# A change to a kernel

A Trainium2 kernel in raw Bass. Each change is traced through the code before it is run; then its result is given, and at the end why.

## The inputs

From the reference program:

~~~python
D_MODEL = 1024
BATCH = 1
SEQ = 256
DEPTH = 1
HEAD_DIM = 64
DIL_GROUPS = ((128, 1), (512, 4), (2048, 16))
DIL_HEADS_PER_GROUP = 4
DIL_HEADS = DIL_HEADS_PER_GROUP * len(DIL_GROUPS)
DIL_OUT = DIL_HEADS_PER_GROUP * HEAD_DIM
SB_HEADS = 8
SB_OUT = SB_HEADS * HEAD_DIM
ROPE_THETA = 500000.0
ROPE_DIMS = HEAD_DIM // 4
Q_BLOCK = 128
N_EXPERTS = 32
TOP_K = 4
D_EXPERT = D_MODEL
SWIGLU_ALPHA = 1.702
SWIGLU_LIMIT = 7.0
MOE_BLOCK = 256
NORM_EPS = 1e-6
NEG_INF = -1e30
IN_COLS = 3 * DIL_HEADS * HEAD_DIM + 3 * SB_HEADS * HEAD_DIM + 2 * D_MODEL
kernel_name = "hybrid_dilated_stickbreaking_moe_layer"
_drawn_inputs = setup_inputs
def setup_inputs(seed: int = 0) -> dict:
    key = jax.random.key(seed)
    ks = jax.random.split(key, 24)
    def normal(k, shape, scale):
        return jax.random.normal(k, shape, jnp.float32) * scale
    L, D, E, F = DEPTH, D_MODEL, N_EXPERTS, D_EXPERT
    positions = (jnp.arange(SEQ, dtype=jnp.int32)[None, :]
                 + jax.random.randint(ks[2], (BATCH, 1), 0, 4096, dtype=jnp.int32))
    return {
        "x": normal(ks[0], (BATCH, SEQ, D), 1.0),
        "c": normal(ks[1], (BATCH, D), 1.0),
        "positions": positions,
        "ada_w": normal(ks[3], (L, D, 6 * D), D ** -0.5),
        "ada_b": normal(ks[4], (L, 6 * D), 0.01),
        "norm_mix_pre": 1.0 + normal(ks[5], (L, D), 0.05),
        "norm_mix_post": 1.0 + normal(ks[6], (L, D), 0.05),
        "norm_ffn_pre": 1.0 + normal(ks[7], (L, D), 0.05),
        "norm_ffn_post": 1.0 + normal(ks[8], (L, D), 0.05),
        "w_in": normal(ks[9], (L, D, IN_COLS), D ** -0.5),
        "w_branch_a": normal(ks[10], (L, DIL_OUT, D), DIL_OUT ** -0.5),
        "w_branch_b": normal(ks[11], (L, SB_OUT, D), SB_OUT ** -0.5),
        "w_out": normal(ks[12], (L, D, D), D ** -0.5),
        "w_router": normal(ks[13], (L, D, E), D ** -0.5),
        "b_router": normal(ks[14], (L, E), 0.01),
        "w_up": normal(ks[15], (L, E, D, 2 * F), D ** -0.5),
        "b_up": normal(ks[16], (L, E, 2 * F), 0.01),
        "w_down": normal(ks[17], (L, E, F, D), F ** -0.5),
        "b_down": normal(ks[18], (L, E, D), 0.01),
    }
def setup_inputs(seed=0):
    import zlib
    import numpy as np
    out = dict(_drawn_inputs(seed))
    spreads = {}
    factors = {'b_up': 8.0, 'b_down': 8.0}
    for name, (base, spread) in spreads.items():
        noise = np.random.default_rng([zlib.crc32(name.encode()), seed]).standard_normal(out[name].shape)
        drawn = base * np.exp(spread * noise) if base else spread * noise
        out[name] = __import__('jax').numpy.asarray(drawn.astype(out[name].dtype))
    for name, factor in factors.items():
        out[name] = (out[name] * factor).astype(out[name].dtype)
    return out
~~~

## The kernel

This version passes the check below. Parts that the changes do not touch are left out, as marked.

~~~python
from contextlib import ExitStack
import numpy as np
import concourse.bass as bass
from concourse import mybir
ALU = mybir.AluOpType
ACT = mybir.ActivationFunctionType
F32 = mybir.dt.float32
I32 = mybir.dt.int32
AX_X = mybir.AxisListType.X
ds = bass.ds
P = 128
D = 1024
KT = D // P
T = 256
TT = T // P
HD = 64
NG, SLOTS = 3, 4
DIL_W = NG * SLOTS * HD
# ... lines 19 to 24 left out
GB = GA + D
HALF = 8
E = 32
# ... lines 28 to 32 left out
SCALE = HD ** -0.5
NEG = -1e30
CW = 512
RING = 6
PASSES = [[(4, 0)], [(2, 0)], [(1, 0)], [(1, 0), (4, 128)], [(1, 0), (2, 128)], [(1, 0), (1, 128)]]
# ... lines 38 to 51 stand in the diff
def constants():
    i = np.arange(P)
    c = np.zeros((P, C_W), np.float32)
    c[:, C_ID:C_ID + P] = np.eye(P)
    c[:, C_ONE:C_ONE + P] = 1.0
    c[:, C_LE:C_LE + P] = i[:, None] <= i[None, :]
    c[:, C_GE:C_GE + P] = i[:, None] >= i[None, :]
    c[:, C_ST:C_ST + P] = i[:, None] < i[None, :]
    c[:, C_NG:C_NG + P] = np.where(i[:, None] < i[None, :], 0.0, NEG)
    c[:, C_IOTA:C_IOTA + T] = np.arange(T)[None, :]
    at = C_MASK
    for tt in range(TT):
        for window, dil in ((128, 1), (512, 4), (2048, 16)):
            dist = (tt * P + i)[:, None] - np.arange((tt + 1) * P)[None, :]
            ok = (dist >= 0) & (dist <= window) & (dist % dil == 0)
            c[:, at:at + dist.shape[1]] = np.where(ok, 0.0, NEG)
            at += dist.shape[1]
    freq = (500000.0 ** (-(np.arange(HALF, dtype=np.float32) * 2.0 / (2 * HALF)))).astype(np.float32)
    c[:, C_FREQ:C_FREQ + HALF] = freq[None, :]
    c[:, C_EPS] = EPS
# ... lines 72 to 77 stand in the diff
    b = np.float32(np.round((2 * np.pi - float(a)) * 2.0 ** 20) / 2.0 ** 20)
    return float(a), float(b), float(np.float32(2 * np.pi - float(a) - float(b)))
class Units:
    def __init__(self, full, free):
        self.full, self.free, self.count, self.place = full, free, [0] * 8, {}
    def add(self, name, bank):
        self.place[name] = (bank, self.count[bank])
        self.count[bank] += 1
    def bank(self, name):
        return self.place[name][0]
    def wait_free(self, eng, name):
        b, n = self.place[name]
        if not isinstance(n, int) or n > 0:
            eng.wait_ge(self.free[b], n)
    def wait_full(self, eng, name):
        b, n = self.place[name]
        eng.wait_ge(self.full[b], n + 1)
    def wait_read(self, eng, name):
        b, n = self.place[name]
        eng.wait_ge(self.free[b], n + 1)
def layer_kernel(nc, a, out):
    ctx = ExitStack()
    with ctx:
# ... lines 101 to 105 left out
        cst = sb("cst", C_W)
        x_res = sb("x_res", TT * D)
        xn = sb("xn", TT * D)
        hT = sb("hT", KT * T)
# ... lines 110 to 112 left out
        grow = sb("grow", D)
        b_down_sb = sb("b_down_sb", D, rows=E)
        bup = sb("bup", CW)
        silu_rep = sb("silu_rep", KT * 32)
        w_router_sb = sb("w_router_sb", KT * E)
        cols = sb("cols", R_N)
        mod = sb("mod", 48)
        small = sb("small", 96)
# ... lines 121 to 123 left out
        b_router_sb = sb("b_router_sb", E, rows=1)
        cls_i = sb("cls_i", E + 1, I32)
        ident = cst[:, C_ID:C_ID + P]
        ones = cst[:, C_ONE:C_ONE + P]
        tri_le = cst[:, C_LE:C_LE + P]
# ... lines 129 to 133 left out
        def chunk(g, width=CW, kt=KT):
            return slot(g)[:, 0:kt * width].rearrange("p (k n) -> p k n", k=kt)
        x3 = x_res[:, :].rearrange("p (t d) -> p t d", t=TT)
        xn3 = xn[:, :].rearrange("p (t d) -> p t d", t=TT)
        hT3 = hT[:, :].rearrange("p (k t) -> p k t", k=KT)
        def region(at, shape):
            n = int(np.prod(shape))
            v = arena[:, at:at + n]
            if len(shape) == 2:
                v = v.rearrange("p (x y) -> p x y", x=shape[0])
            elif len(shape) == 3:
                v = v.rearrange("p (x y z) -> p x y z", x=shape[0], y=shape[1])
            return v
# ... lines 147 to 150 left out
        gates = region(10752, (16, T))
        sbw = region(10752, (10, TRI))
        prob = xn[:, 0:NG * P + NG * T]
        probT = region(8704, (NG, TRI))
        merged = region(0, (KT, T))
        brw = region(2048, (4, T))
        h2 = region(0, (TT, D))
        XT = region(2048, (KT, T))
        hid = region(4096, (2, 4 * CW // 2))
        hidT = region(6144, (2, D))
        Y = region(8192, (2, D))
        S = region(10240, (TT, T))
        Sg = region(10752, (2, TT * P))
        GT = region(11264, (2, T))
        GTg = {4: hT[:, 0:4 * T].rearrange("p (g t) -> p g t", g=4),
               2: hT[:, 4 * T:6 * T].rearrange("p (g t) -> p g t", g=2)}
        xw = region(11776, (8, T))
        pick = yaT[:, :].rearrange("p (c m) -> p c m", c=4)
        lg = region(13824, (8, TT * E))
        posm = region(14336, (TT, E + 1))
        gate = region(14336 + 2 * (E + 1), (TT, E + 1))
# ... lines 172 to 177 stand in the diff
        diag2 = region(2048, (D,))
        psum = ctx.enter_context(nc.psum_tensor("psum", [P, 8 * 512], F32))
        ps = [psum[:, b * 512:(b + 1) * 512] for b in range(8)]
        bank_full = [sem(f"bank_full{b}") for b in range(8)]
        bank_free = [sem(f"bank_free{b}") for b in range(8)]
        slot_full = [sem(f"slot_full{s}") for s in range(RING)]
        ld_cst, ld_rows, ld_x, ld_pos, ld_small = map(sem, (
            "ld_cst", "ld_rows", "ld_x", "ld_pos", "ld_small"))
# ... lines 186 to 191 left out
        dl_p, sig_ready, merged_ready, diag_ready, x1_ready = map(sem, (
            "dl_p", "sig_ready", "merged_ready", "diag_ready", "x1_ready"))
        x1n_ready, sel_ready, lexp_ready, lmax_ready, gate_ready = map(sem, (
            "x1n_ready", "sel_ready", "lexp_ready", "lmax_ready", "gate_ready"))
# ... lines 196 to 199 left out
        rms_ready, sq_ready = map(sem, (
            "rms_ready", "sq_ready"))
# ... lines 202 to 204 left out
        part_full, part_read, gt_zero = sem("part_full"), sem("part_read"), sem("gt_zero")
# ... lines 206 to 209 left out
        def add_chunk(name, src, kt=KT, width=CW):
            where[name] = len(front)
            front.append((src.rearrange("(k p) n -> p k n", p=P), kt, width))
        ada = a["ada_w"][0]
        w_in = a["w_in"][0]
        for m in range(4):
            add_chunk(f"ada{m}", ada[:, m * CW:(m + 1) * CW])
        for name, c0 in (("sbq", QB), ("sbk", KB), ("sbv", VB), ("qk0", 0), ("qk1", CW), ("qk2", 2 * CW), ("va0", VA)):
            add_chunk(name, w_in[:, c0:c0 + CW])
        add_chunk("va1", w_in[:, VA + CW:VA + DIL_W], KT, DIL_W - CW)
        for m in range(4):
# ... lines 221 to 230 stand in the diff
        un = Units(bank_full, bank_free)
        un.add("rows", 7)
        for q in range(4):
            un.add(f"hT{q}", q)
        for m in range(4):
            un.add(f"ar{m}", 4 + m % 2)
        un.add("ada_a", 7)
        rot = []
        for n in ("sbq0", "sbq1", "sbk0", "sbk1", "sbv0", "sbv1", "qk00", "qk01", "qk10", "qk11", "qk20", "qk21",
# ... lines 240 to 247 left out
        for i in range(SLOTS):
# ... lines 249 to 251 left out
            for g in range(NG):
# ... lines 253 to 258 left out
        for m in range(4, 10):
            un.add(f"ar{m}", 4 + m % 2)
        un.add("ada_b", 6)
        un.add("grow1a", 6)
        un.add("grow1b", 7)
        for dh in range(2):
            for tt in range(TT):
# ... lines 266 to 279 stand in the diff
            un.add(f"acc{b}", b)
        released = {}
        for name, unit in [(f"ada{m}", f"ar{m}") for m in range(12)] + [("sbq", "sbq1"), ("sbk", "sbk1"),
                           ("sbv", "sbv1"), ("qk0", "qk01"), ("qk1", "qk11"), ("qk2", "qk21"), ("va0", "va01"),
                           ("va1", "va1"), ("gate0", "g1"), ("gate1", "g3"), ("gate2", "g5"), ("gate3", "g7"),
                           ("wa", "br7"), ("wb", "br7"), ("wo0", "y10"), ("wo1", "y11")]:
            b, n = un.place[unit]
            released[name] = (bank_full[b], n + 1)
# ... lines 288 to 309 left out
        @block.sync
        def _(sp):
            rows = small_rows
            for r, name, count in ((R_C, "c", KT), (R_ADAB, "ada_b", 48), (R_G, "norm_mix_pre", KT),
# ... lines 314 to 320 stand in the diff
                    sp.wait_ge(*released[names[g - RING]])
                sp.dma_start(chunk(g, width, kt), src).then_inc(slot_full[g % RING], 16)
            def expert_chunks(e, first):
                for c in range(6):
                    if first:
                        sp.wait_ge(*released[names[NF + c - RING]])
                    elif c < 4:
                        sp.wait_ge(up_full, e * 4 - 3 + c)
                    else:
                        sp.wait_ge(dn_full, e * 2 - 1 + c - 4)
                    to, full, _ = expert_slot(e, c)
                    to = to.rearrange("p (k n) -> p k n", k=KT)
                    if c < 4:
                        src = a["w_up"][0][ds(e, 1), :, c * CW:(c + 1) * CW]
                        sp.dma_start(to, src.rearrange("e (k p) n -> p (e k) n", p=P)).then_inc(full, 16)
                        continue
                    src = a["w_down"][0][ds(e, 1), :, (c - 4) * CW:(c - 3) * CW]
                    src = src.rearrange("e (u h s f) n -> u h f (e s) n", u=2, h=2, s=SUB)
                    for u in range(2):
                        for h in range(2):
                            sp.dma_start(to[h * 64:(h + 1) * 64, u * SUB:(u + 1) * SUB, :],
# ... lines 342 to 345 left out
            for tt in range(TT):
                sp.wait_ge(out_ready, 2 * (tt + 1))
                sp.dma_start(out[0, tt * P:(tt + 1) * P, :], xn3[:, tt, :]).then_inc(stored, 16)
            sp.wait_ge(stored, 16 * TT)
        @block.tensor
        def _(pe):
            def arrived(name):
                g = where[name]
                pe.wait_ge(slot_full[g % RING], 16 * (g // RING + 1))
                return g
            def fill(name, steps):
                un.wait_free(pe, name)
                for s in steps:
                    ins = pe.matmul(s[0], s[1], s[2], start=s[3], stop=s[4], skip_group_check=True)
                ins.then_inc(bank_full[un.bank(name)], 1)
            def turn(name, pairs):
# ... lines 362 to 364 left out
                ins.then_inc(bank_full[un.bank(name)], 1)
            def bank(name):
                return ps[un.bank(name)]
            def tok_unit(name, w, tt, width=CW, col=0, last=True, first=True):
                o = bank(name)[:, col:col + width]
                return [(o, hT3[:, k, tt * P:(tt + 1) * P], w[:, k, 0:width], k == 0, k == KT - 1) for k in range(KT)]
            def chan_unit(name, w, m0):
                r = []
                for m in range(2):
                    c0 = (m0 + m) * P
# ... lines 375 to 381 stand in the diff
                    fill(name, [(bank(name)[32 * (k % 4):32 * (k % 4) + 32, :], silu_rep[:, k * 32:(k + 1) * 32],
                                 w[:, k, :], k < 4, k >= 4) for k in range(KT)])
                def columns(n, m):
# ... lines 385 to 391 stand in the diff
                pe.wait_ge(silu_ready, 1)
                for n, m in enumerate(ms):
                    rows(m)
                    if n:
                        columns(n - 1, ms[n - 1])
                columns(len(ms) - 1, ms[-1]).then_inc(bank_full[un.bank(unit)], 1)
            pe.wait_ge(ld_cst, 16)
            pe.wait_ge(ld_rows, 96)
            turn("rows", [(bank("rows")[:, 0:R_N], small_rows[:, :], cst[0:R_N, C_ID:C_ID + R_N])])
            for q in range(4):
                if q == 0:
                    pe.wait_ge(xn_ready, 1)
# ... lines 404 to 416 stand in the diff
            def sb_head(h):
                r = slice(h % 2 * HD, h % 2 * HD + HD)
                return sbT[r, h // 2, :], sbT[r, 4 + h // 2, :]
            def sb_scores(h):
# ... lines 421 to 425 left out
                fill(f"z{h}", [(z[:, 0:T], k[:, 0:P], q, True, True),
                               (z[:, T:TRI], k[:, P:T], q[:, P:T], True, True)])
            def sb_sums(h):
# ... lines 429 to 431 left out
                fill(f"c{h}", [(c[:, 0:T], tri_ge, sp_[:, 0:T], True, False),
                               (c[:, P:T], ones, sp_[:, T:TRI], False, True),
                               (c[:, T:TRI], tri_ge, sp_[:, T:TRI], True, True)])
            def sb_out(h):
# ... lines 436 to 444 left out
                if h % 2:
                    ins.then_inc(bank_full[un.bank(name)], 1)
            dil = [("qk00", "qk0", 0), ("qk01", "qk0", 1), ("qk10", "qk1", 0), ("qk11", "qk1", 1),
                   ("qk20", "qk2", 0), ("qk21", "qk2", 1), ("va00", "va0", 0), ("va01", "va0", 1)]
            for h in range(SB_H + 2):
                if h < len(dil):
                    unit, cname, tt = dil[h]
# ... lines 452 to 476 left out
            for i in range(SLOTS):
# ... lines 478 to 501 left out
                for g in range(NG):
                    h = g * SLOTS + i
                    pe.matmul(o[:, 0:T], vtok[:, 0, h * HD:(h + 1) * HD], probT[:, g, 0:T],
                              start=(g == 0), stop=False, skip_group_check=True)
                    ins = pe.matmul(o[:, P:T], vtok[:, 1, h * HD:(h + 1) * HD], probT[:, g, T:TRI],
                                    start=False, stop=(g == NG - 1), skip_group_check=True)
                if i % 2:
                    ins.then_inc(bank_full[un.bank(name)], 1)
            ga_, gb_ = arrived("wa"), arrived("wb")
            wa, wb = chunk(ga_, D, 2), chunk(gb_, D, 4)
            for n in ("sbo0", "sbo1", "sbo2", "sbo3", "dlo0", "dlo1"):
                un.wait_read(pe, n)
            for m in range(KT):
                b = bank(f"br{m}")
                fill(f"br{m}", [(b[:, 0:T], wa[:, k, m * P:(m + 1) * P],
# ... lines 517 to 565 stand in the diff
                un.wait_free(pe, f"acc{b}")
                pe.matmul(ps[b][:, :], gT[0:E, tt * P:(tt + 1) * P], b_down_sb[:, dh * 512:(dh + 1) * 512],
                          start=True, stop=True, skip_group_check=True)
            for n in ("hb00", "hb01", "hb10", "hb11"):
                un.wait_read(pe, n)
            un.wait_read(pe, "grow2a")
            un.wait_read(pe, "grow2b")
            pe.wait_ge(cls_ready, 1)
            def gather(b, q, first, end):
                for i in range(2):
                    for tt in range(TT):
                        ins = pe.matmul(ps[b][:, i * T:i * T + end - first], h2[:, tt, (2 * q + i) * P:(2 * q + i + 1) * P],
                                        S[:, tt, first:end], start=(tt == 0), stop=(tt == 1), skip_group_check=True)
# ... lines 579 to 582 left out
            with pe.Fori(0, E) as e:
                cls = pe.value_load(cls_i[0:1, ds(e, 1)])
                def body(k):
# ... lines 586 to 607 left out
                    else:
                        pe.sem_inc(xe_full, 4)
# ... lines 610 to 660 left out
                    for p, (G, _) in enumerate(passes):
                        W = CW // G
                        for g in range(G):
                            for tt in range(TT):
                                gates_ = (GT[:, p, :] if G == 1 else GTg[G][:, g, :])[:, tt * P:(tt + 1) * P]
                                for d in range(2):
                                    ins = pe.matmul(ps[2 * tt + d][:, g * W:(g + 1) * W], gates_,
                                                    Y[:, p, d * W:(d + 1) * W],
                                                    start=False, stop=True, skip_group_check=True)
# ... lines 670 to 673 left out
                    if n_p == 1:
                        pe.sem_inc(part_full, 8)
                by_class(pe, cls, body)
        @block.scalar
        def _(act):
# ... lines 679 to 689 stand in the diff
                n_sq[0] += 1
                act.activation(junk, src, ACT.Square, accum_out=small[:, dst + tt:dst + tt + 1]).then_inc(sq_ready, 1)
                act.wait_ge(sq_ready, n_sq[0])
                act.activation(small[:, dst + tt:dst + tt + 1], small[:, dst + tt:dst + tt + 1], ACT.Sqrt,
                               scale=1.0 / D, bias=cst[:, C_EPS:C_EPS + 1]).then_inc(rms_ready, 1)
            act.wait_ge(ld_cst, 16)
            for tt in range(TT):
                root_mean_square(x3[:, tt, :], tt, 18, qk[:, tt, 0:D])
            un.wait_read(act, "rows")
            act.activation(small[:, 8:16], cols[:, R_C:R_C + KT], ACT.Exp, scale=-1.0).then_inc(ec_ready, 1)
            act.wait_ge(ang_ready, 1)
            act.activation(rope[:, 4 * 16:6 * 16], rope[:, 2 * 16:4 * 16], ACT.Sin).then_inc(rope_ready, 1)
            def copy_out(name, dst, src=None):
                un.wait_full(act, name)
                b = ps[un.bank(name)]
                ins = act.activation(dst, b[:, :] if src is None else src, ACT.Copy)
# ... lines 706 to 715 stand in the diff
                copy_out(f"sbk{m}", two(sbT[:, 4 + 2 * m:6 + 2 * m, :]))
            for tt in range(TT):
                copy_out(f"sbv{tt}", vtok[:, tt, DIL_W:DIL_W + SB_W])
            def sb_exp(h):
                act.wait_ge(sb_na, h + 1)
                act.activation(sbw[:, 2 + h % 2, :], sbw[:, h % 2, :], ACT.Exp).then_inc(sb_e, 1)
                act.wait_ge(sb_e, h + 1)
                act.activation(sbw[:, h % 2, :], sbw[:, 2 + h % 2, :], ACT.Ln, bias=1.0).then_inc(sb_ln, 1)
            def sb_weights(h):
                act.wait_ge(sb_l, h + 1)
                act.activation(sbw[:, 4 + h % 2, :], sbw[:, 8 + h % 2, :], ACT.Exp).then_inc(sb_w, 1)
            def sb_copy(p):
                copy_out(f"sbo{p}", ybT[:, p * T:(p + 1) * T], ps[un.bank(f"sbo{p}")][:, 0:T])
            dil = [("qk00", 0, 0), ("qk01", 1, 0), ("qk10", 0, 1), ("qk11", 1, 1), ("qk20", 0, 2), ("qk21", 1, 2),
                   ("va00", 0, 3), ("va01", 1, 3)]
            for h in range(SB_H + 2):
                if h < len(dil):
                    n, tt, c = dil[h]
                    dst = qk[:, tt, c * CW:(c + 1) * CW] if c < 3 else vtok[:, tt, 0:CW]
                    copy_out(n, dst)
# ... lines 736 to 743 left out
            for u in range(6):
                copy_out(f"qkT{u}", two(qkT[:, 2 * u:2 * u + 2, :]))
            def gate_copy(n):
                copy_out(f"g{n}", two(gates[:, 2 * n:2 * n + 2, :]))
            for i in range(SLOTS):
                act.wait_ge(dl_max, i + 1)
                act.activation(prob[:, 0:NG * P], prob[:, 0:NG * P], ACT.Exp, bias=small[:, 26:27], scale=SCALE,
                               accum_out=small[:, 28:29]).then_inc(dl_exp, 1)
                act.activation(prob[:, NG * P:], prob[:, NG * P:], ACT.Exp, bias=small[:, 27:28], scale=SCALE,
                               accum_out=small[:, 29:30]).then_inc(dl_exp, 1)
                gate_copy(2 * i)
                for g in range(NG):
                    copy_out(f"pT{i}{g}", probT[:, g, :], ps[un.bank(f"pT{i}{g}")][:, 0:TRI])
                gate_copy(2 * i + 1)
                if i % 2:
                    p = i // 2
                    copy_out(f"dlo{p}", yaT[:, p * T:(p + 1) * T], ps[un.bank(f"dlo{p}")][:, 0:T])
            un.wait_read(act, "g7")
# ... lines 762 to 789 stand in the diff
            act.wait_ge(cls_ready, 1)
            for q in range(4):
                act.wait_ge(xg_full, q + 1)
                rows_out(4 + q, q, 0, P).then_inc(xg_read, 1)
            act.wait_ge(gt_zero, 1)
            with act.Fori(0, E) as e:
                cls = act.value_load(cls_i[0:1, ds(e, 1)])
                def body(k):
# ... lines 798 to 811 left out
                    else:
                        act.wait_ge(xe_full, 4 * e + 4)
                        act.sem_inc(xe_read, 4)
# ... lines 815 to 822 left out
                    if n_p == 1:
                        act.wait_ge(sg_ready, 8 * e + 4)
                        act.sem_inc(sg_ready, 4)
# ... lines 826 to 830 left out
        def _(v):
            n_chain = [0]
            def link(ins):
                n_chain[0] += 1
                ins.then_inc(chain, 1)
                v.wait_ge(chain, n_chain[0])
            def rstd(dst, n):
                v.wait_ge(rms_ready, 2 * n)
                link(v.reciprocal(dst, dst))
            un.wait_full(v, "rows")
            ins = v.tensor_copy(cols[:, :], ps[7][:, 0:R_N])
            ins.then_inc(bank_free[7], 1)
# ... lines 843 to 847 left out
            v.sem_inc(xn_ready, 1)
# ... lines 849 to 856 left out
            v.wait_ge(ld_cst, 16)
# ... lines 858 to 866 left out
            for q, (quarter, add) in enumerate(((0.0, 0.0), (0.25, float(np.pi / 2)))):
                to = arg[:, q * n:(q + 1) * n]
# ... lines 869 to 876 left out
            v.sem_inc(ang_ready, 1)
            def mod_part(unit, m0, m1):
                un.wait_full(v, unit)
                ins = v.tensor_tensor(mod[:, m0:m1], ps[un.bank(unit)][:, 0:m1 - m0], cols[:, m0:m1], ALU.add)
                ins.then_inc(bank_free[un.bank(unit)], 1)
                un.wait_read(v, unit)
# ... lines 883 to 888 left out
            for q in range(4):
                un.wait_full(v, f"hT{q}")
# ... lines 891 to 894 left out
                ins.then_inc(bank_free[q], 1)
            def blocks(ap):
                return ap[:, 0:P], ap[:, T:TRI]
            def sb_first(h):
# ... lines 899 to 903 left out
                v.tensor_scalar(zs, z, SCALE, None, ALU.mult).then_inc(bank_free[un.bank(f"z{h}")], 1)
# ... lines 905 to 908 left out
            def sb_second(h):
# ... lines 910 to 915 left out
                v.sem_inc(sb_sp, 1)
            def sb_third(h):
# ... lines 918 to 920 left out
                ins.then_inc(bank_free[un.bank(f"c{h}")], 1)
# ... lines 922 to 925 left out
                v.sem_inc(sb_l, 1)
# ... lines 927 to 951 left out
            v.sem_inc(rot_done, 1)
            for i in range(SLOTS):
# ... lines 954 to 961 left out
                ins.then_inc(bank_free[2], 1)
# ... lines 963 to 966 left out
                ins.then_inc(bank_free[3], 1)
# ... lines 968 to 973 left out
                ins.then_inc(bank_free[4], 1)
# ... lines 975 to 977 left out
                v.sem_inc(dl_max, 1)
# ... lines 979 to 982 left out
                v.sem_inc(dl_p, 1)
            v.wait_ge(sig_ready, 4)
            for m in range(KT):
                un.wait_full(v, f"br{m}")
                b = ps[un.bank(f"br{m}")]
                v.tensor_tensor(brw[:, 2 * (m % 2), :], b[:, 0:T], gates[:, m, :], ALU.mult)
                ins = v.tensor_tensor(brw[:, 2 * (m % 2) + 1, :], b[:, T:2 * T], gates[:, KT + m, :], ALU.mult)
                ins.then_inc(bank_free[un.bank(f"br{m}")], 1)
                un.wait_read(v, f"br{m}")
                ins = v.tensor_tensor(merged[:, m, :], brw[:, 2 * (m % 2), :], brw[:, 2 * (m % 2) + 1, :], ALU.add)
            link(ins)
            v.sem_inc(merged_ready, 1)
            def diagonals(dst, m0, gain, wait=None):
                link(v.tensor_tensor(small[:, 80:88], mod[:, m0:m0 + KT],
                                     cols[:, R_G + gain * KT:R_G + (gain + 1) * KT], ALU.mult))
                for k in range(KT):
                    ins = v.tensor_scalar(dst[:, k * P:(k + 1) * P], ident, small[:, 80 + k:81 + k], None, ALU.mult)
                link(ins)
                v.sem_inc(diag_ready, 1)
            mod_part("ada_b", 16, 40)
# ... lines 1003 to 1012 stand in the diff
                    ins = v.scalar_tensor_tensor(out=w, in0=ps[un.bank(n_)][:, :], scalar=small[:, 38 + tt:39 + tt],
                                                 in1=grow[:, dh * 512:(dh + 1) * 512], op0=ALU.mult, op1=ALU.mult)
                    ins.then_inc(bank_free[un.bank(n_)], 1)
                    un.wait_read(v, n_)
# ... lines 1017 to 1027 stand in the diff
                    k = 2 * q + i
# ... lines 1029 to 1038 stand in the diff
            link(ins)
            link(v.tensor_scalar(small[:, 50:52], top[:, :, 0:1].rearrange("p a b -> p (a b)"), -1.0, None, ALU.mult))
            v.sem_inc(lmax_ready, 1)
            link(v.memset(top[:, :, TOPK:8], 3e38))
            for tt in range(TT):
                ins = v.match_replace(out=rest[:, tt * E:(tt + 1) * E], in_to_replace=top[:, tt, :],
                                      in_values=logit[:, tt * E:(tt + 1) * E], imm_value=-3e38)
            link(ins)
            link(v.tensor_tensor(sel, rest, logit, ALU.not_equal))
            v.sem_inc(sel_ready, 1)
            v.wait_ge(lexp_ready, 2)
            link(v.tensor_tensor(expl, expl, sel, ALU.mult))
            link(v.tensor_reduce(small[:, 52:54], expl.rearrange("p (t e) -> p t e", t=TT), AX_X, ALU.add))
            link(v.reciprocal(small[:, 54:56], small[:, 52:54]))
            link(v.memset(arena[:, 14336:14336 + 4 * (E + 1)], 0.0))
            link(v.memset(posm2, 0.0))
            for tt in range(TT):
                ins = v.tensor_scalar(gate[:, tt, 0:E], expl[:, tt * E:(tt + 1) * E], small[:, 54 + tt:55 + tt], None,
                                      ALU.mult)
            link(ins)
# ... lines 1059 to 1068 stand in the diff
                v.tensor_scalar(posm2[:, tt, 0:E], lg[:, 4, tt * E:(tt + 1) * E], -1.0 - P, None, ALU.add)
            link(v.memset(lg[:, 6, 0:E + 1], 0.0))
            for least in CLASS_FROM:
# ... lines 1072 to 1081 stand in the diff
                def gated(k):
                    for p, (G, t0) in enumerate(PASSES[k]):
                        slots = cst[:, {1: C_IOTA, 2: C_I64, 4: C_I32}[G]:][:, 0:P]
                        for tt in range(TT):
                            ins = v.tensor_scalar(Sg[:, p, tt * P:(tt + 1) * P], slots,
                                                  (posm2 if t0 else posm)[:, tt, ds(e, 1)],
                                                  gate[:, tt, ds(e, 1)], ALU.is_equal, ALU.mult)
                    ins.then_inc(s_ready, 1)
# ... lines 1090 to 1095 stand in the diff
                v.wait_ge(xg_full, 4 * e + 4)
                v.wait_ge(gt_full, e + 1)
                v.wait_ge(xe_full, 4 * e + 4)
                v.tensor_copy(pick, ident[:, ds(e * 4, 4)].rearrange("p (c m) -> p c m", m=1).broadcast_to(
                    [P, 4, P])).then_inc(pick_ready, 1)
                one_hot(e + 1, v.value_load(cls_i[0:1, ds(e + 1, 1)]))
                def body(k):
                    passes = PASSES[k]
                    n_p = len(passes)
                    def clamped(j):
                        c, p = j // n_p, j % n_p
                        last = p == n_p - 1
                        W = CW // passes[p][0]
# ... lines 1109 to 1115 left out
                    def finish(j):
# ... lines 1117 to 1119 left out
                        v.tensor_tensor(xw[:, 6 + j % 2, 0:h], xw[:, j % 2, 0:h], xw[:, 4 + j % 2, 0:h],
                                        ALU.mult).then_inc(m_ready, 1)
                        v.wait_ge(m_ready, 8 * e + j + 1)
                        to = hid[:, p, c // 2 * 2 * h:(c // 2 + 1) * 2 * h].rearrange("p (q c f) -> p q c f", c=2, f=64)
                        v.scalar_tensor_tensor(out=to[:, :, c % 2, :],
                                               in0=xw[:, 2 + j % 2, 0:h].rearrange("p (q f) -> p q f", f=64), scalar=1.0,
                                               in1=xw[:, 6 + j % 2, 0:h].rearrange("p (q f) -> p q f", f=64),
                                               op0=ALU.add, op1=ALU.mult).then_inc(act_ready, 1)
# ... lines 1128 to 1132 left out
                    if n_p == 1:
                        v.wait_ge(act_ready, 8 * e + 4)
                        for s_ in (g_ready, m_ready, act_ready):
                            v.sem_inc(s_, 4)
# ... lines 1137 to 1152 left out
                    if n_p == 1:
                        v.sem_inc(part_read, 8)
                by_class(v, cls, body)
            rstd(small[:, 46:48], 4)
            un.wait_read(v, "grow2a")
            un.wait_read(v, "grow2b")
            for tt in range(TT):
                for dh in range(2):
# ... lines 1161 to 1163 left out
                    v.tensor_tensor(w, w, x3[:, tt, dh * 512:(dh + 1) * 512], ALU.add).then_inc(out_ready, 1)
# ... lines 1165 to 1178 left out
~~~

## The check

Each version is built for the chip and then run in the instruction-level simulator with its race detector on. The run must end, and the outputs must be finite and agree with the reference within bounds. A version can fail by a data race, a semaphore race, a deadlock, NaN or inf, wrong values, a read of memory that it has not written, or a refusal by the build. The simulator fills memory that was never written with NaN and refuses most reads of bytes that still belong to an earlier tile.

## Change 1, to the kernel above

~~~diff
--- before.py
+++ after.py
@@ -38,14 +38,17 @@
 CLASS_FROM = [33, 65, 129, 161, 193]
 SUB = 4
 TRI = 384
-C_ID, C_ONE, C_LE, C_GE, C_ST, C_NG, C_IOTA = 0, 128, 256, 384, 512, 640, 768
+C_ID = 0
+C_EPS = C_ID + P
+C_SEL = C_EPS + 1
+C_FREQ = C_SEL + 1
+C_FIRST = C_FREQ + HALF
+C_ONE, C_LE, C_GE, C_ST, C_NG, C_IOTA = (C_FIRST + i * P for i in range(6))
 C_MASK = C_IOTA + T
-C_FREQ = C_MASK + NG * P + NG * T
-C_EPS = C_FREQ + HALF
-C_SEL = C_EPS + 1
-C_I32 = C_SEL + 1
+C_I32 = C_MASK + NG * P + NG * T
 C_I64 = C_I32 + P
-C_W = C_I64 + P
+C_STACK = C_I64 + P
+C_W = C_STACK + E
 R_ADAB, R_G = 0, 48
 R_C = R_G + 4 * KT
 R_N = R_C + KT
@@ -72,6 +75,7 @@
     c[:, C_SEL] = i % 32 == 0
     c[:, C_I32:C_I32 + P] = (i % 32)[None, :]
     c[:, C_I64:C_I64 + P] = (i % 64)[None, :]
+    c[:, C_STACK:C_STACK + E] = i[:, None] % E == np.arange(E)[None, :]
     return c
 def two_pi_parts():
     a = np.float32(6.28125)
@@ -172,6 +176,8 @@
         top = region(14336 + 4 * (E + 1), (TT, 8))
         posm2 = region(14336 + 4 * (E + 1) + 16, (TT, E + 1))
         gT = region(14592, (T,))
+        lpT = region(10240, (T,))
+        row2 = region(4096, (D,))
         def junk(tt):
             return arena[:, 8192 + tt * D:8192 + (tt + 1) * D]
         diag1 = hT[:, 0:D]
@@ -221,10 +227,10 @@
             add_chunk(f"gate{m}", w_in[:, GA + m * CW:GA + (m + 1) * CW])
         add_chunk("wa", a["w_branch_a"][0], 2, D)
         add_chunk("wb", a["w_branch_b"][0], 4, D)
+        add_chunk("wo0", a["w_out"][0][:, 0:CW])
         for m in range(4, 10):
             add_chunk(f"ada{m}", ada[:, m * CW:(m + 1) * CW])
-        for m in range(2):
-            add_chunk(f"wo{m}", a["w_out"][0][:, m * CW:(m + 1) * CW])
+        add_chunk("wo1", a["w_out"][0][:, CW:D])
         for m in range(10, 12):
             add_chunk(f"ada{m}", ada[:, m * CW:(m + 1) * CW])
         NF = len(front)
@@ -266,14 +272,15 @@
                 un.add(f"y{tt}{dh}", 2 * tt + dh)
         for q in range(4):
             un.add(f"h2T{q}", 4 + q)
-        un.add("logit", 0)
+        un.add("ar10", 0)
+        un.add("ar11", 1)
+        un.add("ada_c", 0)
+        un.add("lpart", 2)
+        un.add("logit", 3)
         for n, b in (("hb00", 4), ("hb01", 5), ("hb10", 6), ("hb11", 7)):
             un.add(n, b)
-        un.add("ar10", 2)
-        un.add("ar11", 3)
-        un.add("ada_c", 1)
         un.add("gateT", 2)
-        un.add("rank", 3)
+        un.add("rank", 1)
         un.add("grow2a", 4)
         un.add("grow2b", 5)
         for b in range(4):
@@ -314,7 +321,7 @@
                                    (R_G + KT, "norm_mix_post", KT), (R_G + 2 * KT, "norm_ffn_pre", KT),
                                    (R_G + 3 * KT, "norm_ffn_post", KT)):
                 sp.dma_start(rows[r:r + count, :], a[name][0].rearrange("(k p) -> k p", p=P)).then_inc(ld_rows, 16)
-            sp.dma_start(cst[:, :], a["cst"]).then_inc(ld_cst, 16)
+            sp.dma_start(cst[:, 0:C_FIRST], a["cst"][:, 0:C_FIRST]).then_inc(ld_cst, 16)
             sp.dma_start(x3, a["x"][0].rearrange("(t p) d -> p t d", p=P)).then_inc(ld_x, 16)
             for g, (src, kt, width) in enumerate(front):
                 if g >= RING:
@@ -375,7 +382,7 @@
                     r += [(bank(name)[:, m * T:(m + 1) * T], w[:, k, c0:c0 + P], hT3[:, k, :], k == 0, k == KT - 1)
                           for k in range(KT)]
                 return r
-            def ada_part(unit, ms):
+            def ada_part(unit, ms, rows_sb):
                 def rows(m):
                     name = f"ar{m}"
                     w = chunk(arrived(f"ada{m}"))
@@ -385,7 +392,7 @@
                     un.wait_read(pe, f"ar{m}")
                     for q in range(4):
                         ins = pe.matmul(bank(unit)[:, 4 * n + q:4 * n + q + 1],
-                                        grow[:, m % 2 * CW + q * P:m % 2 * CW + (q + 1) * P],
+                                        rows_sb[:, m % 2 * CW + q * P:m % 2 * CW + (q + 1) * P],
                                         cst[:, C_SEL:C_SEL + 1], start=True, stop=True, skip_group_check=True)
                     return ins
                 un.wait_free(pe, unit)
@@ -404,13 +411,21 @@
                 turn(f"hT{q}", [(ps[q][:, i * T + tt * P:i * T + (tt + 1) * P],
                                  xn3[:, tt, (2 * q + i) * P:(2 * q + i + 1) * P], ident)
                                 for i in range(2) for tt in range(TT)])
-            ada_part("ada_a", range(4))
-            for q in range(4):
-                un.wait_read(pe, f"hT{q}")
+            ada_part("ada_a", range(4), grow)
             for n in ("sbq", "sbk"):
                 g = arrived(n)
                 for m in range(2):
-                    fill(f"{n}{m}", chan_unit(f"{n}{m}", chunk(g), 2 * m))
+                    steps = chan_unit(f"{n}{m}", chunk(g), 2 * m)
+                    if n == "sbq" and m == 0:
+                        un.wait_free(pe, "sbq0")
+                        for k in range(KT - 1):
+                            if k % 2 == 0:
+                                un.wait_read(pe, f"hT{k // 2}")
+                            pe.matmul(steps[k][0], steps[k][1], steps[k][2], start=k == 0, stop=False,
+                                      skip_group_check=True)
+                        steps = steps[KT - 1:]
+                    fill(f"{n}{m}", steps)
+            pe.wait_ge(ld_cst, 32)
             g = arrived("sbv")
             for tt in range(TT):
                 fill(f"sbv{tt}", tok_unit(f"sbv{tt}", chunk(g), tt))
@@ -517,49 +532,60 @@
                                         yaT[:, k * T:(k + 1) * T], k == 0, k == 1) for k in range(2)] +
                             [(b[:, T:2 * T], wb[:, k, m * P:(m + 1) * P],
                               ybT[:, k * T:(k + 1) * T], k == 0, k == 3) for k in range(4)])
-            ada_part("ada_b", range(4, 10))
+            def y_unit(tt, dh):
+                w = chunk(arrived(f"wo{dh}"))
+                n = f"y{tt}{dh}"
+                fill(n, [(bank(n)[:, :], merged[:, k, tt * P:(tt + 1) * P], w[:, k, :], k == 0, k == KT - 1)
+                         for k in range(KT)])
+            pe.wait_ge(merged_ready, 1)
+            y_unit(0, 0)
+            y_unit(1, 0)
+            ada_part("ada_b", range(4, 10), grow)
             def spread(unit, n, dg, half):
                 pe.wait_ge(diag_ready, n)
                 fill(unit, [(bank(unit)[:, :], ones, dg[:, half * 512:(half + 1) * 512], True, True)])
+            y_unit(0, 1)
             spread("grow1a", 1, diag1, 0)
             spread("grow1b", 1, diag1, 1)
-            pe.wait_ge(merged_ready, 1)
-            for dh in range(2):
-                g = arrived(f"wo{dh}")
-                for tt in range(TT):
-                    n = f"y{tt}{dh}"
-                    fill(n, [(bank(n)[:, :], merged[:, k, tt * P:(tt + 1) * P], chunk(g)[:, k, :],
-                                    k == 0, k == KT - 1) for k in range(KT)])
-            pe.wait_ge(x1n_ready, 1)
+            y_unit(1, 1)
+            ada_part("ada_c", range(10, 12), row2)
+            pe.wait_ge(x1n_ready, 2)
             for q in range(4):
                 turn(f"h2T{q}", [(ps[4 + q][:, i * T + tt * P:i * T + (tt + 1) * P],
                                   xn3[:, tt, (2 * q + i) * P:(2 * q + i + 1) * P], ident)
                                  for i in range(2) for tt in range(TT)])
-            for q in range(4):
-                un.wait_read(pe, f"h2T{q}")
             pe.wait_ge(ld_small, 64)
-            fill("logit", [s for tt in range(TT) for s in
-                           [(ps[0][:, tt * E:(tt + 1) * E], hT3[:, k, tt * P:(tt + 1) * P],
-                             w_router_sb[:, k * E:(k + 1) * E], k == 0, False) for k in range(KT)] +
-                           [(ps[0][:, tt * E:(tt + 1) * E], cst[0:1, C_ONE:C_ONE + P],
-                             b_router_sb[0:1, :], False, True)]])
-            for tt in range(TT):
+            un.wait_free(pe, "lpart")
+            for k in range(KT):
+                if k % 2 == 0:
+                    un.wait_read(pe, f"h2T{k // 2}")
+                ins = pe.matmul(ps[2][E * (k % 4):E * (k % 4 + 1), 0:T], w_router_sb[:, k * E:(k + 1) * E], hT3[:, k, :],
+                                start=k < 4, stop=k >= 4, skip_group_check=True)
+            ins.then_inc(bank_full[2], 1)
+            def turn_back(tt):
                 for hf in range(2):
                     n = f"hb{tt}{hf}"
                     turn(n, [(bank(n)[:, k * P:(k + 1) * P], hT3[:, 4 * hf + k, tt * P:(tt + 1) * P], ident)
                              for k in range(4)])
-            ada_part("ada_c", range(10, 12))
+            turn_back(0)
+            un.wait_read(pe, "lpart")
+            fill("logit", [s for tt in range(TT) for s in
+                           [(ps[3][:, tt * E:(tt + 1) * E], lpT[:, tt * P:(tt + 1) * P], cst[:, C_STACK:C_STACK + E],
+                             True, False),
+                            (ps[3][:, tt * E:(tt + 1) * E], cst[0:1, C_ONE:C_ONE + P], b_router_sb[0:1, :],
+                             False, True)]])
+            turn_back(1)
             pe.wait_ge(sel_ready, 1)
             sel = lg[:, 2, :]
-            fill("rank", [(ps[3][:, 0:E], tri_le, sel[:, 0:E], True, True),
-                          (ps[3][:, E:2 * E], ones, sel[:, 0:E], True, False),
-                          (ps[3][:, E:2 * E], tri_le, sel[:, E:2 * E], False, True),
-                          (ps[3][:, 2 * E:3 * E], ones, sel[:, 0:E], True, False),
-                          (ps[3][:, 2 * E:3 * E], ones, sel[:, E:2 * E], False, True)])
+            fill("rank", [(ps[1][:, 0:E], tri_le, sel[:, 0:E], True, True),
+                          (ps[1][:, E:2 * E], ones, sel[:, 0:E], True, False),
+                          (ps[1][:, E:2 * E], tri_le, sel[:, E:2 * E], False, True),
+                          (ps[1][:, 2 * E:3 * E], ones, sel[:, 0:E], True, False),
+                          (ps[1][:, 2 * E:3 * E], ones, sel[:, E:2 * E], False, True)])
+            spread("grow2a", 2, diag2, 0)
+            spread("grow2b", 2, diag2, 1)
             pe.wait_ge(gate_ready, 1)
             turn("gateT", [(ps[2][0:E, tt * P:(tt + 1) * P], gate[:, tt, 0:E], ident) for tt in range(TT)])
-            spread("grow2a", 2, diag2, 0)
-            spread("grow2b", 2, diag2, 1)
             un.wait_read(pe, "gateT")
             for b in range(4):
                 tt, dh = b // 2, b % 2
@@ -679,11 +705,6 @@
             for tt in range(TT):
                 act.dma_start(pos_i[:, tt:tt + 1], a["positions"][0, tt * P:(tt + 1) * P].rearrange(
                     "(p o) -> p o", o=1)).then_inc(ld_pos, 16)
-            act.dma_start(bup[:, :], a["b_up"][0].rearrange("e (c n) -> (e c) n", c=4)).then_inc(ld_small, 16)
-            act.dma_start(w_router_sb[:, :].rearrange("p (k n) -> p k n", k=KT),
-                          a["w_router"][0].rearrange("(k p) n -> p k n", p=P)).then_inc(ld_small, 16)
-            act.dma_start(b_router_sb[:, :], a["b_router"]).then_inc(ld_small, 16)
-            act.dma_start(b_down_sb[:, :], a["b_down"][0]).then_inc(ld_small, 16)
             act.wait_ge(ld_x, 16)
             n_sq = [0]
             def root_mean_square(src, tt, dst, junk):
@@ -706,10 +727,16 @@
                 ins.then_inc(bank_free[un.bank(name)], 1)
             def two(ap):
                 return ap.rearrange("p a b -> p (a b)")
-            def ada_rows(ms):
+            def ada_rows(ms, to):
                 for m in ms:
-                    copy_out(f"ar{m}", grow[:, m % 2 * CW:(m % 2 + 1) * CW])
-            ada_rows(range(4))
+                    copy_out(f"ar{m}", to[:, m % 2 * CW:(m % 2 + 1) * CW])
+            ada_rows(range(4), grow)
+            act.dma_start(cst[:, C_FIRST:], a["cst"][:, C_FIRST:]).then_inc(ld_cst, 16)
+            act.dma_start(bup[:, :], a["b_up"][0].rearrange("e (c n) -> (e c) n", c=4)).then_inc(ld_small, 16)
+            act.dma_start(w_router_sb[:, :].rearrange("p (k n) -> p k n", k=KT),
+                          a["w_router"][0].rearrange("(k p) n -> p k n", p=P)).then_inc(ld_small, 16)
+            act.dma_start(b_router_sb[:, :], a["b_router"]).then_inc(ld_small, 16)
+            act.dma_start(b_down_sb[:, :], a["b_down"][0]).then_inc(ld_small, 16)
             for m in range(2):
                 copy_out(f"sbq{m}", two(sbT[:, 2 * m:2 * m + 2, :]))
             for m in range(2):
@@ -762,28 +789,30 @@
             for q in range(4):
                 act.activation(two(gates[:, 4 * q:4 * q + 4, :]), two(gates[:, 4 * q:4 * q + 4, :]),
                                ACT.Sigmoid).then_inc(sig_ready, 1)
-            ada_rows(range(4, 10))
+            ada_rows(range(4, 10), grow)
             copy_out("grow1a", grow[:, 0:512])
             copy_out("grow1b", grow[:, 512:D])
             for tt in range(TT):
                 for dh in range(2):
                     un.wait_full(act, f"y{tt}{dh}")
                 root_mean_square(psum[:, 2 * tt * 512:(2 * tt + 2) * 512], tt, 38, junk(tt))
-            for tt in range(TT):
+                if tt == 1:
+                    ada_rows(range(10, 11), row2)
                 act.wait_ge(x1_ready, 2 * tt + 2)
                 root_mean_square(x3[:, tt, :], tt, 42, junk(tt))
+            ada_rows(range(11, 12), row2)
+            copy_out("lpart", lpT, ps[2][:, 0:T])
+            act.wait_ge(lmax_ready, 1)
+            for tt in range(TT):
+                act.activation(lg[:, 1, tt * E:(tt + 1) * E], lg[:, 0, tt * E:(tt + 1) * E], ACT.Exp,
+                               bias=small[:, 50 + tt:51 + tt]).then_inc(lexp_ready, 1)
             for tt in range(TT):
                 for hf in range(2):
                     copy_out(f"hb{tt}{hf}", h2[:, tt, hf * 512:(hf + 1) * 512])
-            ada_rows(range(10, 12))
-            act.wait_ge(lmax_ready, 1)
-            for tt in range(TT):
-                act.activation(lg[:, 1, tt * E:(tt + 1) * E], lg[:, 0, tt * E:(tt + 1) * E], ACT.Exp,
-                               bias=small[:, 50 + tt:51 + tt]).then_inc(lexp_ready, 1)
-            copy_out("gateT", gT[0:E, :], ps[un.bank("gateT")][0:E, 0:T])
             act.wait_ge(x1_ready, 4)
             copy_out("grow2a", grow[:, 0:512])
             copy_out("grow2b", grow[:, 512:D])
+            copy_out("gateT", gT[0:E, :], ps[un.bank("gateT")][0:E, 0:T])
             def rows_out(b, q, first, end):
                 return act.activation(XT[:, 2 * q:2 * q + 2, first:end],
                                       ps[b][:, :].rearrange("p (i t) -> p i t", i=2)[:, :, 0:end - first], ACT.Copy)
@@ -1003,10 +1032,11 @@
             un.wait_full(v, "g7")
             diagonals(diag1, 16, 1)
             scale_cols(72, 32, 2)
-            rstd(small[:, 38:40], 2)
             un.wait_read(v, "grow1a")
             un.wait_read(v, "grow1b")
             for tt in range(TT):
+                v.wait_ge(rms_ready, 3 + 2 * tt)
+                link(v.reciprocal(small[:, 38 + tt:39 + tt], small[:, 38 + tt:39 + tt]))
                 for dh in range(2):
                     n_ = f"y{tt}{dh}"
                     w = xn3[:, tt, dh * 512:(dh + 1) * 512]
@@ -1017,11 +1047,10 @@
                     r = x3[:, tt, dh * 512:(dh + 1) * 512]
                     link(v.tensor_tensor(r, r, w, ALU.add))
                     v.sem_inc(x1_ready, 1)
-            rstd(small[:, 42:44], 3)
-            for tt in range(TT):
-                ins = v.tensor_scalar(xn3[:, tt, :], x3[:, tt, :], small[:, 42 + tt:43 + tt], None, ALU.mult)
-            link(ins)
-            v.sem_inc(x1n_ready, 1)
+                v.wait_ge(rms_ready, 4 + 2 * tt)
+                link(v.reciprocal(small[:, 42 + tt:43 + tt], small[:, 42 + tt:43 + tt]))
+                v.tensor_scalar(xn3[:, tt, :], x3[:, tt, :], small[:, 42 + tt:43 + tt], None,
+                                ALU.mult).then_inc(x1n_ready, 1)
             for q in range(4):
                 un.wait_full(v, f"h2T{q}")
                 for i in range(2):
@@ -1029,10 +1058,12 @@
                     ins = v.tensor_scalar(hT3[:, k, :], ps[4 + q][:, i * T:(i + 1) * T], small[:, 72 + k:73 + k],
                                           mod[:, 24 + k:25 + k], ALU.mult, ALU.add)
                 ins.then_inc(bank_free[4 + q], 1)
+            mod_part("ada_c", 40, 48)
+            diagonals(diag2, 40, 3)
             un.wait_full(v, "logit")
             logit, expl, sel, rest = lg[:, 0, :], lg[:, 1, :], lg[:, 2, :], lg[:, 3, :]
-            ins = v.tensor_copy(logit, ps[0][:, 0:TT * E])
-            ins.then_inc(bank_free[0], 1)
+            ins = v.tensor_copy(logit, ps[3][:, 0:TT * E])
+            ins.then_inc(bank_free[3], 1)
             un.wait_read(v, "logit")
             for tt in range(TT):
                 ins = v.max(top[:, tt, :], logit[:, tt * E:(tt + 1) * E])
@@ -1059,10 +1090,10 @@
             v.sem_inc(gate_ready, 1)
             un.wait_full(v, "rank")
             for tt in range(TT):
-                ins = v.tensor_tensor(lg[:, 4, tt * E:(tt + 1) * E], ps[3][:, tt * E:(tt + 1) * E],
+                ins = v.tensor_tensor(lg[:, 4, tt * E:(tt + 1) * E], ps[1][:, tt * E:(tt + 1) * E],
                                       sel[:, tt * E:(tt + 1) * E], ALU.mult)
-            ins = v.tensor_copy(lg[:, 5, 0:E], ps[3][:, 2 * E:3 * E])
-            ins.then_inc(bank_free[3], 1)
+            ins = v.tensor_copy(lg[:, 5, 0:E], ps[1][:, 2 * E:3 * E])
+            ins.then_inc(bank_free[1], 1)
             un.wait_read(v, "rank")
             for tt in range(TT):
                 v.tensor_scalar(posm[:, tt, 0:E], lg[:, 4, tt * E:(tt + 1) * E], -1.0, None, ALU.add)
@@ -1072,10 +1103,6 @@
                 link(v.scalar_tensor_tensor(out=lg[:, 6, 0:E], in0=lg[:, 5, 0:E], scalar=least - 0.5,
                                             in1=lg[:, 6, 0:E], op0=ALU.is_ge, op1=ALU.add))
             v.tensor_copy(cls_i[:, :], lg[:, 6, 0:E + 1]).then_inc(cls_ready, 1)
-            mod_part("ada_c", 40, 48)
-            diagonals(diag2, 40, 3)
-            un.wait_full(v, "hb11")
-            v.memset(hT[:, 0:6 * T], 0.0).then_inc(gt_zero, 1)
             def one_hot(e, cls):
                 for tt in range(TT):
                     ins = v.tensor_scalar(S[:, tt, :], iota, posm[:, tt, ds(e, 1)], None, ALU.is_equal)
@@ -1090,6 +1117,8 @@
                 by_class(v, cls, gated)
             v.wait_ge(cls_ready, 1)
             one_hot(0, v.value_load(cls_i[0:1, 0:1]))
+            un.wait_full(v, "hb11")
+            v.memset(hT[:, 0:6 * T], 0.0).then_inc(gt_zero, 1)
             v.wait_ge(ld_small, 64)
             with v.Fori(0, E) as e:
                 cls = v.value_load(cls_i[0:1, ds(e, 1)])
~~~

### Trace

1. The diff, in order.
- Constants: `cst` is laid out again. ID, EPS, SEL and FREQ come first (`C_FIRST` = 128+1+1+8 = 138), and `C_STACK` adds 32 columns.
- `lpT` = arena 10240..10496; `row2` = arena 4096..5120.
- `front`: `wo0` moves ahead of ada4..9 and `wo1` goes ahead of ada10.
- Units: ar10 on bank 0, ar11 on 1, ada_c on 0, lpart on 2, logit on 3, rank on 1.
- sync: only columns 0..138 of `cst` are loaded. The rest is loaded by scalar, after the first `ada_rows`, with the small loads moved there too.
- tensor: `ada_part` takes a row buffer; sbq0 is split; the y units are spread out; ada_c moves ahead of h2T; the router becomes lpart then logit; rank is on bank 1; the grow2 spreads precede gateT.
- scalar: the copies follow the new order.
- vector: rstd is done per `tt`, mod_part ada_c and diag2 move earlier, and the `hT` memset moves after `one_hot(0)`.

2. The split constants. `ld_cst` reaches 16 by the sync DMA. Scalar passes `act.wait_ge(ld_cst, 16)` before it issues the second one. Can the second DMA's increments satisfy a wait for 16? No, because the first has reached 16 in full before the second is issued. Tensor uses ID (88 columns of it) and SEL before `pe.wait_ge(ld_cst, 32)`, both below column 138. `ones`, the triangles and iota come after 32. Vector has no printed wait for 32, but its masks follow `z{h}` results, which tensor fills after passing 32. This closes for the printed lines. Lines 849 to 856 and 858 to 866 are left out.

3. Growth of `cst` is 32 fp32 columns, 128 bytes per partition, which is small.

4. The order of `front` against its use. Tensor now uses wa, wb, wo0, ada4..9, wo1, ada10, ada11, the same as the chunk order. `released["wo0"]` is y10, and `y_unit(1, 0)` is the last user of wo0. `released["wo1"]` is y11, its last user. The last six names are ada7, ada8, ada9, wo1, ada10, ada11, and all have a release entry. Closed.

5. The split of sbq0. `chan_unit` gives steps (m=0, k=0..7), then (m=1, k=0..7). The early loop issues k=0..6, with waits for hT0 at k=0, hT1 at k=2, hT2 at k=4 and hT3 at k=6. `steps[7:]` holds k=7 of m=0 with stop, then m=1. The first matmul has start, the next ones do not, and m=1's start clears bits only once m=0 is complete. The second `wait_free` in `fill` waits for the same value, already met. Closed.

6. Bank order up to the y units. y00 bank 0, y01 bank 1, y10 bank 2, y11 bank 3, ar4..9 on 4/5, ada_b and grow1a on 6, grow1b on 7. Tensor fills y00, y10, ar4..9 with ada_b, y01, grow1a, grow1b, y11, which keeps the order of each bank. Vector waits `rms_ready` 3 before it reads y00. Scalar's first loop gives 3 and 4 for tt=0, then 5 and 6 for tt=1, which match `3 + 2 * tt` and `4 + 2 * tt`.

7. `ada_part("ada_c", range(10, 12), row2)`. The helper runs, in this order:
`un.wait_free(pe, unit)`
`pe.wait_ge(silu_ready, 1)`
`for n, m in enumerate(ms): rows(m)`.
The wait for the column unit's bank comes before any row unit is filled. For ada_a the unit is on bank 7 and the rows on 4/5. For ada_b the unit is on 6 and the rows on 4/5. What happens for ada_c, whose bank 0 is also ar10's?

8. The numbers. Let c be the count of bank 0 after y00 has been added. `un.add("ar10", 0)` gives ar10 place (0, c). `un.add("ada_c", 0)` then gives ada_c place (0, c+1). ar11 is on bank 1. `wait_free` does `eng.wait_ge(self.free[b], n)`, so for ada_c tensor waits for `bank_free[0]` >= c+1. The releases of bank 0 through y00 number c, the last being vector's `ins.then_inc(bank_free[un.bank(n_)], 1)`. Release number c+1 is ar10's, made by scalar in `copy_out("ar10", ...)`, printed as `ins.then_inc(bank_free[un.bank(name)], 1)`.

9. Can scalar make that release? `copy_out` begins with `un.wait_full(act, name)`, that is `bank_full[0]` >= c+1. Only tensor's `fill("ar10", ...)` raises it, inside `rows(10)`, which stands after the `wait_free` in tensor's own program. Tensor is stopped at that wait, so `rows(10)` never issues. Scalar stops in `ada_rows(range(10, 11), row2)` at tt=1, and the cycle is closed: tensor waits for scalar, scalar for tensor.

10. Could another increment of `bank_free[0]` fill in? Scalar's `root_mean_square` over y00/y01 raises only `sq_ready` and `rms_ready`. Vector frees each y unit once. The remaining printed release of bank 0 (ada_c's) comes after the stuck point. An extra release in an earlier left-out line would upset the exact counts of `Units`, and no printed line shows one. Before the change ada_c was on bank 1, ar10 on 2 and ar11 on 3, so `wait_free` needed only y01's release.

11. Vector, for completeness. At tt=1 it waits for `rms_ready` 6, which scalar gives only after ada row 10 is copied, so vector stops too. Sync waits for released ada chunks and later for `out_ready`. No engine can break the cycle.

12. The remaining places. Bank orders later are consistent: 1 is y01, ar11, rank, acc1; 2 is y10, lpart, gateT, acc2; 3 is y11, logit, acc3. lpart writes 32-partition groups 0..3 with start at k<4 and accumulates at k>=4; each group is its own quadrant, so no start clears another's bits under the Trainium skill's PSUM page. The fold by `C_STACK` sums the four groups. `lpT` lies in S, which vector writes only after the logit unit is full. `row2` lies in hid, written after ada_c is full. The memset of `hT` still follows `un.wait_full(v, "hb11")`. None of these fails before step 9.

13. Weighing. The one fault found is the self-wait on bank 0: ada_c's place counts ar10's release before ar10 is filled. It is independent of timing and met before the router work. No race or unwritten read was found ahead of it in the printed lines. The forecast is a deadlock, with tensor at `un.wait_free` for ada_c and scalar at `wait_full` for ar10.

Verdict before the run: it deadlocks (chance of passing: 3 in 100).

### Result

The version deadlocked.

~~~text
DeadlockException: Deadlock detected!
simulate(): machine quiescent with 29 timeline(s) still parked — deadlock:
  core 0 I-1094: parked on SemWait { wait: SyncWait { sync_type: semaphore, id: 108, ant_name: Some("bank_free0"), wait_mode: sem_ge_imm, wait_value: Some(22), wait_reg: None }, receive_overhead_ns: 12 }
  core 0 I-119: parked on SemWait { wait: SyncWait { sync_type: semaphore, id: 100, ant_name: Some("bank_full0"), wait_mode: sem_ge_imm, wait_value: Some(22), wait_reg: None }, receive_overhead_ns: 0 }
  core 0 I-2962: parked on SemWait { wait: SyncWait { sync_type: semaphore, id: 100, ant_name: Some("bank_full0"), wait_mode: sem_ge_imm, wait_value: Some(22), wait_reg: None }, receive_overhead_ns: 8 }
[cut]
~~~

## Trying a fix

Steps 7 to 9 found this. I-1094 is tensor waiting for `bank_free0` at 22 on behalf of `ada_c`; the two `bank_full0` waits for 22 both need `ar10`, likely scalar's copy and sync's slot wait. The message is cut. `ada_c` needs a bank neither row unit uses.

~~~diff
--- before.py
+++ after.py
@@ -275,5 +275,5 @@
         un.add("ar10", 0)
         un.add("ar11", 1)
-        un.add("ada_c", 0)
+        un.add("ada_c", 2)
         un.add("lpart", 2)
         un.add("logit", 3)
~~~

On bank 2 `ada_c` follows `y10`, which vector frees after `rms_ready` 5, before anything needs `ar10`. `lpart` then waits for the release in vector's `mod_part("ada_c", 40, 48)`, which comes before vector's wait for `logit`, so no new cycle forms. Its count stays in the order of filling. The remaining risk is a race or an overlap with `row2` or `lpT` in left-out lines, which the deadlock hid. Chance of passing: 84 in 100.

The patched version passed the check.

The run confirms that tensor gets past `ada_c` and that nothing behind it fails the check; the patched version was not run on a chip. The patch cures the fault. It adds two orderings: `ar10` now also waits for `y10`'s release, and `lpart` for `ada_c`'s. By the same reasoning bank 3 would serve too, between `y11` and `logit`; that was not run. In the forecast, "before anything needs `ar10`" is false: scalar may already be waiting for it; vector's release of `y10` merely does not depend on it.

## Why change 1 failed

The rule: a unit's wait for its bank counts the release of every unit placed earlier there, so each of those must be filled before the wait in tensor's program. `ada_part` calls `un.wait_free(pe, unit)` before `rows(m)`. Before the change `ada_c` was on bank 1 and its rows on 2 and 3, so the early wait was harmless. A chip would hang too (not run): the Trainium skill's page on debugging hangs names unsatisfiable semaphore waits as a cause.

The trace in hindsight. The forecast of a deadlock was right, and steps 7 to 9 decided it. Step 2 says "Tensor uses ID (88 columns of it)"; the hT turns pass the whole `ident`, 128 columns, while 88 is the `rows` turn. All 128 lie below 138, so the conclusion stands. Step 10 leaned on left-out lines for the absence of an extra release of bank 0; the parked wait settles that doubt. Step 2's account of vector's use of the late constants rested on left-out lines as well, but the patched version keeps the same split load and passed.

To carry over. When a change moves units between banks whose waits count releases in order, check each helper that waits for one unit's bank before it fills others: if an earlier place on that bank belongs to a unit filled after the wait, the engine waits on itself.
